# A change to a kernel

A Trainium2 kernel in Tile for eight cores. Each change is traced through the code before it is run; then its result is given, and at the end why.

## The inputs

From the reference program:

~~~python
D_MODEL = 1024
BATCH = 1
SEQ = 1024
DEPTH = 1
CHUNK = 64
D_MIX = D_MODEL
HEAD_DIM = 64
SGU_WIDTH = D_MIX // 4
SGU_HEADS = SGU_WIDTH // HEAD_DIM
SGU_BLOCK = 128
S5_WIDTH = D_MIX // 4
S5_GROUP = 16
S5_N_GROUPS = S5_WIDTH // S5_GROUP
S5_STATE = 64
S5_DT_MIN = 0.001
S5_DT_MAX = 0.1
ATTN_WIDTH = D_MIX // 2
ATTN_HEADS = ATTN_WIDTH // HEAD_DIM
BAND_CHUNKS = 9
BAND = BAND_CHUNKS * CHUNK
MAX_REL = 256
IN_COLS = 2 * SGU_WIDTH + S5_WIDTH + 3 * ATTN_WIDTH
OUT_NORM_GROUP = 64
N_EXPERT_GROUPS = 4
EXPERTS_PER_GROUP = 4
N_EXPERTS = N_EXPERT_GROUPS * EXPERTS_PER_GROUP
TOP_K = 2
D_EXPERT = D_MODEL // 4
EPS = 1e-6
NEG_INF = -1e30
kernel_name = "hybrid_chunk_causal_parallel_heads_hmoe"
~~~

## The kernel

This version passes the check below. Parts that the changes do not touch are left out, as marked.

~~~python
import ml_dtypes
import numpy as np
import concourse.bass as bass
from concourse import mybir
from concourse.libnrt import CoreAddress, get_dma_mask_from_physical, logical_to_physical_core_id
DEBUG = False
G8 = [list(range(8))]
BF = mybir.dt.bfloat16
F16 = mybir.dt.float16
F32 = mybir.dt.float32
U32 = mybir.dt.uint32
A = mybir.AluOpType
ACT = mybir.ActivationFunctionType
X = mybir.AxisListType.X
EPS = 1e-6
def input_shard_spec():
    c8 = ("core_a", "core_b", "hbm")
    c4 = ("core_a", "core_b")
    s = {"rel_bias": (None, c8, None)}
    for k in ("s5_lambda_re", "s5_lambda_im"):
        s[k] = (None, c8, None)
    s["s5_log_dt"] = (None, c8)
# ... lines 23 to 28 left out
def _const_table():
    t = np.zeros((128, 1280), np.float32)
    i = np.arange(128)
    t[:, 0:128] = np.eye(128)
    t[:, 128:256] = np.eye(128)[::-1]
    t[:, 256:384] = (i[:, None] <= i[None, :])
    t[:, 384:640] = np.arange(256)[None, :]
    for e in range(4):
        t[e, 640 + 128 * e:640 + 128 * (e + 1)] = 1.0
    t[:, 1152:1156] = np.arange(4)[None, :] * 64.0 - 1.0
    t[:, 1156] = 1.0
    return t.astype(ml_dtypes.bfloat16)
def kernel(tc, ins, outs):
    nc = tc.nc
    out = outs[0]
    V, S, T, GP, SP = nc.vector, nc.scalar, nc.tensor, nc.gpsimd, nc.sync
    def dbg(name, ap, dtype=None):
        if DEBUG:
            d = nc.dram_tensor("dbg_" + name, list(ap.shape), dtype or ap.dtype)
            GP.dma_start(out=d[tuple(slice(None) for _ in ap.shape)], in_=ap)
    from contextlib import ExitStack
    with ExitStack() as es:
        E = mybir.EngineType
        es.enter_context(tc.manual_schedule(engines={E.SP, E.PE, E.DVE, E.Activation, E.Pool}))
        pool = es.enter_context(tc.tile_pool(name="sb", bufs=1))
        work = es.enter_context(tc.tile_pool(name="wk", bufs=2))
        psum = es.enter_context(tc.tile_pool(name="ps", bufs=1, space=bass.MemoryType.PSUM))
        def one(shape, dt, name="pone"):
            return psum.tile(shape, dt, name=name, tag="one", bufs=4)
        def big(shape, dt, name="pbig"):
            return psum.tile(shape, dt, name=name, tag="big", bufs=2)
        def sb(shape, dt, name, tag=None):
            return pool.tile(shape, dt, name=name, tag=tag or name)
        cst = sb([128, 1280], BF, "cst")
        ct = nc.inline_tensor(_const_table(), name="ctab")
        ident, J, UT, iota = cst[:, 0:128], cst[:, 128:256], cst[:, 256:384], cst[:, 384:640]
# ... lines 65 to 67 left out
        pid = SP.partition_id()
        xown = sb([128, 1024], BF, "xown")
        SP.dma_start(out=xown[:], in_=ins["x"][0, bass.ds(pid * 128, 128), :])
        S.dma_start(out=cst[:, 0:256], in_=ct[:, 0:256])
        S.dma_start(out=rows[0:8, :], in_=ins["norm_mix"][0].rearrange("(k p) -> k p", p=128))
        S.dma_start(out=rows[8:16, :], in_=ins["norm_ffn"][0].rearrange("(k p) -> k p", p=128))
        GP.dma_start(out=s5p[:, 0:1], in_=ins["s5_lambda_re"][0].rearrange("g p -> (g p)").unsqueeze(1))
        GP.dma_start(out=s5p[:, 1:2], in_=ins["s5_lambda_im"][0].rearrange("g p -> (g p)").unsqueeze(1))
        for g in range(2):
            GP.dma_start(out=s5p[64 * g:64 * g + 64, 2:3], in_=ins["s5_log_dt"][0, g:g + 1].partition_broadcast(64))
        erow = sb([1, 1024], BF, "erow", "uv")
        GP.dma_start(out=erow[:, 0:384], in_=ins["rel_bias"][0, 0:1, 129:513])
        w_in = ins["w_in"]
        wraw = sb([128, 8, 224], BF, "wraw")
# ... lines 82 to 84 left out
        def bcast_row(eng, name, ap, n):
            t = sb([128, n], BF, name)
            eng.dma_start(out=t[:], in_=ap.partition_broadcast(128))
            return t
# ... lines 89 to 96 left out
        def rsqrt_(ap):
            n = ap.free_size()
            GP.tensor_tensor(out=ap, in0=ap, in1=nhalf[:, 0:n].rearrange("p (a b) -> p a b", a=ap.shape[1])
                             if len(ap.shape) == 3 else nhalf[:, 0:n], op=A.pow)
# ... lines 101 to 105 left out
        xoT = xs[:, 0:1024].rearrange("p (k t) -> p k t", t=128)
# ... lines 107 to 110 left out
        S.activation(out=junk[:], in_=xown[:], func=ACT.Square, accum_out=xsf[:, 512:513])
        V.tensor_copy(out=xoT[:], in_=pt[:])
# ... lines 113 to 120 left out
        edram = nc.dram_tensor("edram", [1, 1024], BF)
        H = sb([128, 640], BF, "H")
        eap = edram[:, :]
        V.tensor_copy(out=erow[:, 384:1024], in_=erow[:, 383:384].broadcast_to([1, 640]))
        GP.dma_start(out=edram[:, :], in_=erow[:])
# ... lines 126 to 160 left out
        def ld(n):
            for _ in range(n):
                if loads:
                    dst, src = loads.pop(0)
                    SP.dma_start(out=dst, in_=src, allow_slow_non_contiguous=True)
        wout = sb([128, 8, 1024], BF, "wout")
# ... lines 167 to 179 left out
        for e in range(4):
            paced.append((wd[e][:], ins["w_down"][0, e].rearrange("(k p) f -> p k f", p=128)))
        def pace(eng, n=1):
            for _ in range(n):
                if paced:
                    dst, src = paced.pop(0)
                    eng.memset(dst[0:1, 0, 0:1], 0.0)
                    SP.dma_start(out=dst, in_=src)
# ... lines 188 to 190 left out
        V.tensor_copy(out=gT[:], in_=pg[:])
        xog = sb([128, 8, 128], F16, "xog", "late")
        PR = sb([128, 2, 9], F32, "PR")
        GP.memset(PR[:, 0, 0:1], 1.0)
        GP.memset(PR[:, 1, 0:1], 0.0)
        SE = sb([128, 2, 8, 2, 16], F32, "SE")
        OE = sb([128, 2, 9, 2, 16], F32, "OE")
        BE = sb([128, 2, 2, 16], F32, "BE")
        GP.memset(SE[:], 0.0)
        GP.memset(OE[:], 0.0)
        GP.memset(BE[:], 0.0)
        Z = [sb([128, 2, 192], F32, "Za"), sb([128, 2, 192], F32, "Zb")]
        GP.memset(Z[0][:, :, 0:64], 0.0)
        GP.memset(Z[1][:, :, 0:64], 0.0)
        TM = sb([128, 2, 4, 32], F32, "TM")
        GP.memset(TM[:], 0.0)
        Vt = sb([128, 8, 65], F16, "Vt")
        GP.memset(Vt[:, :, 64:65], 1.0)
        GP.tensor_tensor(out=xog[:], in0=xoT[:], in1=gT[:, 0:8].unsqueeze(2).broadcast_to([128, 8, 128]), op=A.mult)
        vown, rown = sb([128, 1], F32, "vown"), sb([128, 1], F32, "rown")
        GP.tensor_scalar(out=vown[:], in0=xsf[:, 512:513], scalar1=1.0 / 1024, scalar2=EPS, op0=A.mult, op1=A.add)
        GP.tensor_tensor(out=rown[:], in0=vown[:], in1=nhalf[:, 0:1], op=A.pow)
        vx = sb([128, 8], F32, "vx")
        rstd = sb([128, 8], F32, "rstd")
        GP.tensor_scalar(out=vx[:].unsqueeze(2), in0=xgf[:, :, 512:513], scalar1=1.0 / 1024, scalar2=EPS, op0=A.mult, op1=A.add)
        GP.tensor_tensor(out=rstd[:], in0=vx[:], in1=nhalf[:, 0:8], op=A.pow)
        pf = sb([128, 4], F32, "pf")
        V.tensor_copy(out=pf[:, 0:3], in_=s5p[:, 0:3])
        sc = sb([128, 24], F32, "sc")
        def c1(j):
            return sc[:, j:j + 1]
        RM = 12582912.0
        P1 = 6.28125
        P2 = float(2 * np.pi - 6.28125)
        LIM = 3.1415925
        S.activation(out=c1(0), in_=pf[:, 2:3], func=ACT.Exp)
        V.tensor_tensor(out=c1(1), in0=pf[:, 0:1], in1=c1(0), op=A.mult)
        whi = sb([128, 8, 224], F16, "whi")
        wlo = sb([128, 8, 128], BF, "wlo")
        for k in range(8):
            S.activation(out=whi[:, k, :], in_=wraw[:, k, :], func=ACT.Copy, scale=gT[:, k:k + 1])
        S.activation(out=c1(3), in_=c1(1), func=ACT.Exp)
        V.tensor_tensor(out=c1(4), in0=pf[:, 1:2], in1=c1(0), op=A.mult)
        V.tensor_scalar(out=c1(5), in0=c1(4), scalar1=float(np.pi / 2), scalar2=None, op0=A.add)
        V.tensor_scalar(out=sc[:, 13:15], in0=sc[:, 4:6], scalar1=float(1 / (2 * np.pi)), scalar2=RM, op0=A.mult, op1=A.add)
        V.tensor_scalar(out=sc[:, 13:15], in0=sc[:, 13:15], scalar1=-RM, scalar2=None, op0=A.add)
        V.scalar_tensor_tensor(out=sc[:, 4:6], in0=sc[:, 13:15], scalar=-P1, in1=sc[:, 4:6], op0=A.mult, op1=A.add)
        V.scalar_tensor_tensor(out=sc[:, 4:6], in0=sc[:, 13:15], scalar=-P2, in1=sc[:, 4:6], op0=A.mult, op1=A.add)
        V.tensor_scalar(out=sc[:, 4:6], in0=sc[:, 4:6], scalar1=-LIM, scalar2=LIM, op0=A.max, op1=A.min)
        S.activation(out=sc[:, 6:8], in_=sc[:, 4:6], func=ACT.Sin)
        for k in range(8):
            V.scalar_tensor_tensor(out=wlo[:, k, :], in0=wraw[:, k, 0:128], scalar=gT[:, k:k + 1],
                                   in1=whi[:, k, 0:128], op0=A.mult, op1=A.subtract)
        qkg = sb([128, 64], F32, "qkg")
        V.scalar_tensor_tensor(out=qkg[:], in0=qg[:], scalar=0.125, in1=kg[:], op0=A.mult, op1=A.mult)
        V.tensor_tensor(out=c1(9), in0=pf[:, 0:1], in1=pf[:, 0:1], op=A.mult)
        V.scalar_tensor_tensor(out=c1(9), in0=pf[:, 1:2], scalar=pf[:, 1:2], in1=c1(9), op0=A.mult, op1=A.add)
        V.reciprocal(out=c1(9), in_=c1(9))
        V.tensor_scalar(out=c1(10), in0=pf[:, 1:2], scalar1=-1.0, scalar2=None, op0=A.mult)
        id16 = sb([128, 128], F16, "id16")
        V.tensor_copy(out=id16[:], in_=ident)
        idf = sb([128, 128], F32, "idf")
        V.tensor_copy(out=idf[:], in_=ident)
        V.tensor_tensor(out=PR[:, 0, 1:2], in0=c1(7), in1=c1(3), op=A.mult)
        V.tensor_tensor(out=PR[:, 1, 1:2], in0=c1(6), in1=c1(3), op=A.mult)
        ctmp = sb([128, 2, 16], F32, "ctmp")
        def cmul(dre, dim, are, aim, bre, bim, n):
            t = ctmp[:, 0, 0:n]
            u = ctmp[:, 1, 0:n]
            V.tensor_scalar(out=t, in0=aim, scalar1=bim, scalar2=-1.0, op0=A.mult, op1=A.mult)
            V.tensor_scalar(out=u, in0=aim, scalar1=bre, scalar2=None, op0=A.mult)
            V.scalar_tensor_tensor(out=dre, in0=are, scalar=bre, in1=t, op0=A.mult, op1=A.add)
            V.scalar_tensor_tensor(out=dim, in0=are, scalar=bim, in1=u, op0=A.mult, op1=A.add)
        V.tensor_scalar(out=c1(8), in0=PR[:, 0, 1:2], scalar1=-1.0, scalar2=None, op0=A.add)
        cmul(c1(11), c1(12), c1(8), PR[:, 1, 1:2], pf[:, 0:1], c1(10), 1)
        V.tensor_scalar(out=sc[:, 11:13], in0=sc[:, 11:13], scalar1=c1(9), scalar2=None, op0=A.mult)
        Bb = sb([128, 2, 16], F32, "Bb")
# ... lines 268 to 272 left out
        t2 = sb([128, 9, 16], F32, "t2")
        def cexp(dst, pw, n, b, qs=(0, 1)):
            for q in qs:
                p0 = pw[:, q, :].unsqueeze(2).broadcast_to([128, n, 16])
                p1 = pw[:, 1 - q, :].unsqueeze(2).broadcast_to([128, n, 16])
                GP.tensor_tensor(out=t1[:, 0:n, :], in0=p0, in1=b[:, 0, :].unsqueeze(1).broadcast_to([128, n, 16]), op=A.mult)
                GP.tensor_tensor(out=t2[:, 0:n, :], in0=p1, in1=b[:, 1, :].unsqueeze(1).broadcast_to([128, n, 16]), op=A.mult)
                for g in range(2):
                    ps = slice(64 * g, 64 * g + 64)
                    GP.tensor_tensor(out=dst[ps, q, :, g, :], in0=t1[ps, 0:n, :], in1=t2[ps, 0:n, :],
                                     op=A.subtract if q == 0 else A.add)
        PRv = sb([128, 2, 8], F32, "PRv")
        for l in range(8):
            V.tensor_copy(out=PRv[:, :, 7 - l:8 - l], in_=PR[:, :, l:l + 1])
        def be():
            for g in range(2):
                ps = slice(64 * g, 64 * g + 64)
                GP.tensor_copy(out=BE[ps, 0, g, :], in_=Bb[ps, 0, :])
                GP.tensor_scalar(out=BE[ps, 1, g, :], in0=Bb[ps, 1, :], scalar1=-1.0, scalar2=None, op0=A.mult)
        qk = sb([128, 8, 384], F16, "qk")
        QKT = sb([128, 3, 1024], F16, "QKT")
        zs = sb([128, 8, 32], F32, "zs")
        Uc = sb([128, 8, 32], F32, "Uc")
        zq_, rq_ = {}, {}
        def proj(b):
            z = one([128, 2, 224], F32, "z")
            for u in range(2):
                i = 2 * b + u
                for k in range(8):
                    lhsT = xg[:, i, 128 * k:128 * (k + 1)]
                    T.matmul(z[:, u, :], lhsT=lhsT, rhs=whi[:, k, :], start=(k == 0), stop=False)
                    T.matmul(z[:, u, 0:128], lhsT=lhsT, rhs=wlo[:, k, :], start=False, stop=(k == 7))
            zq = work.tile([128, 2, 128], F32, name="zq")
            V.tensor_copy(out=zq[:], in_=z[:, :, 0:128])
            sq = work.tile([128, 4, 64], F32, name="sq")
            S.activation(out=sq[:].rearrange("p (u h) d -> p u (h d)", u=2), in_=z[:, :, 0:128], func=ACT.Square)
            ss = work.tile([128, 4], F32, name="ss")
            V.tensor_reduce(out=ss[:], in_=sq[:], axis=X, op=A.add)
            ev = work.tile([128, 2], F32, name="ev")
            V.tensor_scalar(out=ev[:], in0=vx[:, 2 * b:2 * b + 2], scalar1=EPS, scalar2=None, op0=A.mult)
            rq = work.tile([128, 2, 2], F32, name="rq")
            V.scalar_tensor_tensor(out=rq[:], in0=ss[:].rearrange("p (u h) -> p u h", h=2), scalar=1.0 / 64,
                                   in1=ev[:].unsqueeze(2).broadcast_to([128, 2, 2]), op0=A.mult, op1=A.add)
            rsqrt_(rq[:])
            for u in range(2):
                i = 2 * b + u
                S.activation(out=zs[:, i, :], in_=z[:, u, 192:224], func=ACT.Copy, scale=rstd[:, i:i + 1])
                SP.dma_start(out=Uc[16 * i:16 * (i + 1), :, :], in_=zs[:, i, :])
                S.activation(out=Vt[:, i, 0:64], in_=z[:, u, 128:192], func=ACT.Copy, scale=rstd[:, i:i + 1])
            zq_[b], rq_[b] = zq, rq
        def projB(b):
            zq, rq = zq_[b], rq_[b]
            qn = work.tile([128, 2, 2, 64], F32, name="qn")
            V.tensor_tensor(out=qn[:], in0=zq[:].rearrange("p u (h d) -> p u h d", d=64),
                            in1=rq[:].unsqueeze(3).broadcast_to([128, 2, 2, 64]), op=A.mult)
            V.tensor_tensor(out=qn[:, :, 0, :], in0=qn[:, :, 0, :], in1=qkg[:].unsqueeze(1).broadcast_to([128, 2, 64]), op=A.mult)
            dst = qk[:, 2 * b:2 * b + 2, :].rearrange("p u (a d) -> p u a d", d=64)
            V.tensor_copy(out=dst[:, :, 0, :], in_=qn[:, :, 0, :])
            V.tensor_copy(out=dst[:, :, 2:4, :], in_=qn[:, :, 1:2, :].broadcast_to([128, 2, 2, 64]))
            V.tensor_tensor(out=dst[:, :, 1, :], in0=qn[:, :, 0, :], in1=dst[:, :, 0, :], op=A.subtract)
            V.tensor_tensor(out=dst[:, :, 4:6, :], in0=qn[:, :, 1:2, :].broadcast_to([128, 2, 2, 64]),
                            in1=dst[:, :, 2:4, :], op=A.subtract)
        def projT(b):
            for u in range(2):
                i = 2 * b + u
                pq = one([128, 3, 128], F16, "pq")
                for a in range(3):
                    T.transpose(pq[:, a, :], qk[:, i, 128 * a:128 * (a + 1)], id16[:])
                S.copy(out=QKT[:, :, 128 * i:128 * (i + 1)], in_=pq[:])
        def oe():
            GP.tensor_scalar(out=OEn[:], in0=OE[:, 1, 1:9, :, :], scalar1=-1.0, scalar2=None, op0=A.mult)
        s5cf = sb([128, 2, 16], F32, "s5cf")
        OEn = sb([128, 8, 2, 16], F32, "OEn")
        AK = sb([128, 3, 7], F32, "AK")
        def ak(k):
            are, aim = AK[:, 0, k - 1:k], AK[:, 1, k - 1:k]
            V.tensor_scalar(out=ctmp[:, 0, 0:1], in0=aim, scalar1=aim, scalar2=-1.0, op0=A.mult, op1=A.mult)
            V.tensor_scalar(out=AK[:, 1, k:k + 1], in0=aim, scalar1=are, scalar2=2.0, op0=A.mult, op1=A.mult)
            V.scalar_tensor_tensor(out=AK[:, 0, k:k + 1], in0=are, scalar=are, in1=ctmp[:, 0, 0:1], op0=A.mult, op1=A.add)
        def aks():
            V.tensor_copy(out=AK[:, 0:2, 0:1], in_=PR[:, :, 8:9])
            for k in range(1, 7):
                ak(k)
            V.tensor_scalar(out=AK[:, 2, :], in0=AK[:, 1, :], scalar1=-1.0, scalar2=None, op0=A.mult)
        ST = sb([128, 2, 2, 128], F32, "ST")
        KT = sb([32, 8, 32], F32, "KT")
        s5df = sb([32, 1], F32, "s5df")
        U = sb([128, 2, 128], F32, "U")
        zt = sb([128, 2, 128], F32, "zt")
        done = []
        def gen_s5():
            for q in range(2):
                pst = one([128, 2, 128], F32, "pst")
                for hf in range(2):
                    T.transpose(pst[:, hf, :], SE[:, q, 4 * hf:4 * hf + 4, :, :].rearrange("p s g h -> p (s g h)"), idf[:])
                S.copy(out=ST[:, q, :, :], in_=pst[:])
            pu = one([128, 2, 128], F32, "pu")
# ... lines 370 to 373 left out
            yield
            px = one([128, 2, 128], F32, "px")
            for q in range(2):
                for hf in range(2):
                    T.matmul(px[:, q, :], lhsT=ST[:, q, hf, :], rhs=U[:, hf, :], start=(hf == 0), stop=(hf == 1))
            yield
            V.tensor_copy(out=Z[0][:, :, 64:192], in_=px[:])
            for k in range(7):
                a_, b_ = Z[k % 2], Z[(k + 1) % 2]
                d = 1 << k
                V.scalar_tensor_tensor(out=zt[:], in0=a_[:, :, 64 - d:192 - d], scalar=AK[:, 0, k:k + 1], in1=a_[:, :, 64:192],
                                       op0=A.mult, op1=A.add)
                V.scalar_tensor_tensor(out=b_[:, 0, 64:192], in0=a_[:, 1, 64 - d:192 - d], scalar=AK[:, 2, k:k + 1],
                                       in1=zt[:, 0, :], op0=A.mult, op1=A.add)
                V.scalar_tensor_tensor(out=b_[:, 1, 64:192], in0=a_[:, 0, 64 - d:192 - d], scalar=AK[:, 1, k:k + 1],
                                       in1=zt[:, 1, :], op0=A.mult, op1=A.add)
                if k % 2 == 0:
                    yield
            while not done:
                yield
            Hs = Z[1]
            py = one([128, 2, 128], F32, "py")
            for ht in range(2):
                T.matmul(py[:, ht, :], lhsT=TM[:, 0].rearrange("p t c -> p (t c)"), rhs=U[:, ht, :], start=True, stop=False)
                if ht == 1:
                    T.matmul(py[:, ht, :], lhsT=TM[:, 1].rearrange("p t c -> p (t c)"), rhs=U[:, 0, :], start=False, stop=False)
                T.matmul(py[:, ht, :], lhsT=OE[:, 0, 1 + 4 * ht:5 + 4 * ht].rearrange("p t g h -> p (t g h)"),
                         rhs=Hs[:, 0, 63:191], start=False, stop=False)
                T.matmul(py[:, ht, :], lhsT=OEn[:, 4 * ht:4 * ht + 4].rearrange("p t g h -> p (t g h)"),
                         rhs=Hs[:, 1, 63:191], start=False, stop=True)
            yield
            pyf = py[:].rearrange("p a b -> p (a b)")
            S.activation(out=y2[:], in_=pyf, func=ACT.Square)
            S.activation(out=yr[:], in_=pyf, func=ACT.Copy, scale=0.5)
            yield
            V.tensor_scalar(out=y2[:], in0=y2[:], scalar1=0.044715, scalar2=1.0, op0=A.mult, op1=A.add)
            V.tensor_tensor(out=y2[:], in0=y2[:], in1=yr[:], op=A.mult)
            yield
            S.activation(out=y2[:], in_=y2[:], func=ACT.Tanh, scale=2 * 0.7978845608028654)
            yield
            V.scalar_tensor_tensor(out=yg[:].rearrange("p a b -> p (a b)"), in0=y2[:], scalar=1.0, in1=yr[:], op0=A.add, op1=A.mult)
# ... lines 415 to 419 left out
            S.copy(out=ysend[:], in_=pyt[:].rearrange("p a (b c) -> p (a b) c", c=32))
            with tc.collective(replica_groups=G8, shared_outs=[yrecv[:]], sems=1) as cc:
                inc = cc.remote_dma_broadcast_einops(yrecv[:], ysend[:], remote_sem=cc.sems[0],
                                                     rearrange="R (S c) t f -> S (c t) R f", sizes={"t": 8})
                cc.wait_inc(cc.sems[0], inc, acquire=[yrecv[:]])
            dbg("yrecv", yrecv[:])
        def gen_s5w():
            yield from gen_oe()
            pk = one([32, 8, 32], F32, "pk")
            for q in range(2):
                T.matmul(pk[:].rearrange("p l c -> p (l c)"), lhsT=BE[:, q, :, :].rearrange("p g h -> p (g h)"),
                         rhs=OE[:, q, 0:8, :, :].rearrange("p l g h -> p (l g h)"), start=(q == 0), stop=(q == 1))
            yield
            S.copy(out=KT[:], in_=pk[:])
            yield
            V.scalar_tensor_tensor(out=KT[:, 0, :], in0=idf[0:32, 0:32], scalar=s5df[:], in1=KT[:, 0, :], op0=A.mult, op1=A.add)
            for s_ in range(4):
                ps = slice(32 * s_, 32 * s_ + 32)
                GP.tensor_copy(out=TM[ps, 0, s_:4, :], in_=KT[:, 0:4 - s_, :])
                GP.tensor_copy(out=TM[ps, 1, :, :], in_=KT[:, 4 - s_:8 - s_, :])
                if s_ % 2:
                    yield
            done.append(1)
        def gen_oe():
            GP.tensor_copy(out=s5cf[:], in_=s5c[:])
            GP.tensor_copy(out=s5df[:], in_=s5d[:])
            cexp(OE, PR, 9, s5cf, (0,))
            yield
            cexp(OE, PR, 9, s5cf, (1,))
            yield
            oe()
            yield
# ... lines 452 to 455 left out
        yrecv = sb([128, 8, 32], F32, "yrecv")
        oall = sb([128, 1024], F16, "oall")
        def gen_norm(src, dst, gain, scale, nm):
            sq_ = sb([128, 4, 64], F32, nm + "sq", "gnsq")
            S.activation(out=sq_[:].rearrange("p g d -> p (g d)"), in_=src, func=ACT.Square)
            yield
            r_ = sb([128, 4], F32, nm + "r")
            V.tensor_reduce(out=r_[:], in_=sq_[:], axis=X, op=A.add)
            V.tensor_scalar(out=r_[:], in0=r_[:], scalar1=scale * scale / 64, scalar2=EPS, op0=A.mult, op1=A.add)
            rsqrt_(r_[:])
            yield
            yield
            if scale != 1.0:
                V.tensor_scalar(out=r_[:], in0=r_[:], scalar1=scale, scalar2=None, op0=A.mult)
            for h in range(4):
                V.scalar_tensor_tensor(out=dst[:, 64 * h:64 * (h + 1)], in0=src[:, 64 * h:64 * (h + 1)], scalar=r_[:, h:h + 1],
                                       in1=gain[:, 64 * h:64 * (h + 1)], op0=A.mult, op1=A.mult)
# ... lines 473 to 477 left out
        oa = sb([128, 256], F32, "oa")
        def sgu_a():
            psg = one([128, 512], F32, "psg")
            for k in range(8):
                T.matmul(psg[:], lhsT=xog[:, k, :], rhs=wsgu[:, k, :], start=(k == 0), stop=(k == 7))
            S.activation(out=uv[:], in_=psg[:], func=ACT.Gelu_apprx_tanh, scale=rown[:])
            S.activation(out=junk[:, 0:256], in_=uv[:, 256:512], func=ACT.Square, accum_out=vst[:, 0:1])
        def gen_sgu():
            V.tensor_scalar(out=vst[:, 1:2], in0=vst[:, 0:1], scalar1=1.0 / 256, scalar2=EPS, op0=A.mult, op1=A.add)
            rsqrt_(vst[:, 1:2])
            pws = one([128, 4, 128], BF, "pws")
            for h in range(4):
                T.transpose(pws[:, h, :], sguw[:, h, :], ident)
            yield
            S.copy(out=wsT[:], in_=pws[:])
            GP.memset(wsT[64:128, :, 0:64], 0.0)
            pb = one([128, 4], BF, "pb")
            T.transpose(pb[:], sgub_r[:], ident[0:4, 0:4])
            yield
            V.tensor_copy(out=sgb[:], in_=pb[:])
            V.scalar_tensor_tensor(out=vn[:], in0=uv[:, 256:512], scalar=vst[:, 1:2], in1=sgun[:], op0=A.mult, op1=A.mult)
            yield
            pv = one([128, 256], F32, "pv")
            for h in range(4):
                T.matmul(pv[:, 64 * h:64 * (h + 1)], lhsT=wsT[:, h, :], rhs=vn[:, 64 * h:64 * (h + 1)], start=True, stop=True)
            yield
            for h in range(4):
                V.scalar_tensor_tensor(out=oa[:, 64 * h:64 * (h + 1)], in0=pv[:, 64 * h:64 * (h + 1)], scalar=sgb[:, h:h + 1],
                                       in1=uv[:, 64 * h:64 * (h + 1)], op0=A.add, op1=A.mult)
            yield from gen_norm(oa[:], oall[:, 0:256], onorm[:, 0:256], 1.0, "oa")
            yield
            yield from gen_ot(0)
        oT = sb([128, 8, 128], F16, "oT")
        def gen_ot(c):
            pot = one([128, 2, 128], F16, "pot")
            for k in range(2):
                T.transpose(pot[:, k, :], oall[:, 256 * c + 128 * k:256 * c + 128 * (k + 1)], id16[:])
            yield
            S.copy(out=oT[:, 2 * c:2 * c + 2, :], in_=pot[:])
        wrh = sb([128, 8, 20], BF, "wrh")
        wrl = sb([128, 8, 20], BF, "wrl")
        Ms = sb([128, 20], F32, "Ms")
        Mg = sb([128, 8, 20], F32, "Mg")
        Mh = sb([128, 8, 20], F16, "Mh")
        Ml = sb([128, 8, 20], BF, "Ml")
# ... lines 523 to 551 left out
        def att_s(i):
            j0 = max(0, i - 4)
            nb = i - j0 + 1
            nk = nb * 128
            ps = big([128, 1024], F32, "psS")
            for c0 in range(0, nk, 512):
                c1_ = min(nk, c0 + 512)
                ks = slice(j0 * 128 + c0, j0 * 128 + c1_)
                T.matmul(ps[:, c0:c1_], lhsT=QKT[:, 0, 128 * i:128 * (i + 1)], rhs=QKT[:, 1, ks], start=True, stop=False)
                T.matmul(ps[:, c0:c1_], lhsT=QKT[:, 0, 128 * i:128 * (i + 1)], rhs=QKT[:, 2, ks], start=False, stop=False)
                for c in range(c0, c1_, 128):
                    b = 4 - (nb - 1) + c // 128
                    T.matmul(ps[:, c:c + 128], lhsT=H[:, 512 - 128 * b:640 - 128 * b], rhs=J, start=False, stop=(c + 128 == c1_))
            nm = work.tile([128, 1], F32, name="nm")
            V.tensor_reduce(out=nm[:], in_=ps[:, 0:nk], axis=X, op=A.max, negate=True)
            pe = work.tile([128, 640], F16, name="pe")
            S.activation(out=pe[:, 0:nk], in_=ps[:, 0:nk], func=ACT.Exp, bias=nm[:])
            pe_[i] = pe
        def att_o(i):
            half, u = divmod(i, 4)
            j0 = max(0, i - 4)
            nb = i - j0 + 1
            ppt = one([128, 5, 128], F16, "ppt")
            for c in range(nb):
                T.transpose(ppt[:, c, :], pe_[i][:, 128 * c:128 * (c + 1)], id16[:])
            PT = work.tile([128, 5, 128], F16, name="PT")
            if i % 2:
                S.copy(out=PT[:, 0:nb, :], in_=ppt[:, 0:nb, :])
            else:
                V.tensor_copy(out=PT[:, 0:nb, :], in_=ppt[:, 0:nb, :])
            PT_[i] = PT
        def att_v(i):
            half, u = divmod(i, 4)
            j0 = max(0, i - 4)
            nb = i - j0 + 1
            PT = PT_[i]
            if u == 0:
                po_[half] = one([128, 4, 65], F32, "po")
            for c in range(nb):
                T.matmul(po_[half][:, u, :], lhsT=PT[:, c, :], rhs=Vt[:, j0 + c, :], start=(c == 0), stop=(c == nb - 1))
        def gen_attn(half):
            of = work.tile([128, 4, 65], F32, name="of")
            V.tensor_copy(out=of[:], in_=po_[half][:])
            osq = work.tile([128, 4, 65], F32, name="osq")
            S.activation(out=osq[:], in_=po_[half][:], func=ACT.Square)
            yield
            oss = work.tile([128, 4], F32, name="oss")
            V.tensor_reduce(out=oss[:], in_=osq[:, :, 0:64], axis=X, op=A.add)
            es2 = work.tile([128, 4], F32, name="es2")
# ... lines 601 to 608 left out
        yflat = yrecv[:].rearrange("p r c -> p (r c)")
        def gen_glu():
            pgt = one([128, 2, 128], F32, "pgt")
            for k in range(2):
                T.transpose(pgt[:, k, :], yflat[:, 128 * k:128 * (k + 1)], idf[:])
            yield
            yT = sb([128, 2, 128], F16, "yT")
            V.tensor_copy(out=yT[:], in_=pgt[:])
            yield
            pgl = one([128, 256], F32, "pgl")
            for k in range(2):
                T.matmul(pgl[:], lhsT=yT[:, k, :], rhs=gluw[:, k, :], start=(k == 0), stop=False)
            T.matmul(pgl[:], lhsT=UT[0:1, :], rhs=glub[:], start=False, stop=True)
            yield
            th = sb([128, 256], F32, "th")
            S.activation(out=th[:], in_=pgl[:], func=ACT.Tanh, scale=0.5)
            yield
            ob = sb([128, 256], F32, "ob")
            V.scalar_tensor_tensor(out=ob[:], in0=th[:], scalar=1.0, in1=yflat, op0=A.add, op1=A.mult)
            yield from gen_norm(ob[:], oall[:, 256:512], onorm[:, 256:512], 0.5, "ob")
            yield
            yield from gen_ot(1)
        def x2_start():
            for k in range(8):
                T.matmul(plg[:], lhsT=xoT[:, k, :], rhs=wrh[:, k, :], start=(k == 0), stop=False)
                T.matmul(plg[:], lhsT=xoT[:, k, :], rhs=wrl[:, k, :], start=False, stop=False)
            for n in range(2):
                cs = slice(512 * n, 512 * (n + 1))
                T.matmul(x2p[:, cs], lhsT=ident, rhs=xown[:, cs], start=True, stop=False)
        def x2_own(k0):
            for k in range(k0, k0 + 2):
                for n in range(2):
                    cs = slice(512 * n, 512 * (n + 1))
                    T.matmul(x2p[:, cs], lhsT=oT[:, k, :], rhs=wout[:, k, cs], start=False, stop=False)
        tasks = []
        def bg(n=1):
            for _ in range(n):
                for g_ in list(tasks):
                    try:
                        next(g_)
                    except StopIteration:
                        tasks.remove(g_)
        def drain():
            while tasks:
                bg()
        warm = big([128, 512], F32, "warm")
        for _ in range(16):
            T.matmul(warm[:], lhsT=ident, rhs=xown[:, 0:512], start=True, stop=True)
        proj(0)
        proj(1)
        cexp(SE, PRv, 8, Bb, (0,))
        projB(0)
        projT(0)
        ld(4)
        proj(2)
        sgu_a()
        projB(1)
        projT(1)
        cexp(SE, PRv, 8, Bb, (1,))
        GP.memset(H[0:64, 0:64], -1e30)
        GP.memset(H[64:128, 576:640], -1e30)
        ld(2)
        proj(3)
        ld(100)
        projB(2)
        att_s(0)
        projT(2)
        be()
        projB(3)
        aks()
        tasks += [gen_s5w()]
        att_s(1)
        projT(3)
        att_o(0)
        tasks += [gen_s5()]
        bg()
        for i in range(2, 8):
            att_s(i)
            bg()
            att_o(i - 1)
            bg()
            att_v(i - 2)
            bg()
            pace(GP, 2 if i < 4 else 1)
            if i == 3:
                tasks.append(gen_sgu())
            if i == 5:
                tasks.append(gen_attn(0))
            if i == 6:
                tasks.append(gen_fold())
        att_o(7)
        bg()
        att_v(6)
# ... lines 702 to 704 left out
        for _ in an:
            bg()
        drain()
        dbg("osend", osend[:])
        orecv = sb([128, 8, 64], F16, "orecv")
        with tc.collective(replica_groups=G8, shared_outs=[orecv[:]], sems=1) as cc:
            inc = cc.remote_dma_broadcast_einops(orecv[:], osend[:], remote_sem=cc.sems[0], rearrange="R p S f -> S p R f")
            cc.wait_inc(cc.sems[0], inc, acquire=[orecv[:]])
        x2p = big([128, 1024], F32, "x2p")
        plg = one([128, 20], F32, "plg")
        x2_start()
        x2_own(0)
        oflat = orecv[:].rearrange("p r c -> p (r c)")
        pot2 = one([128, 4, 128], F16, "pot2")
        for k in range(4):
            T.transpose(pot2[:, k, :], oflat[:, 128 * k:128 * (k + 1)], id16[:])
        V.tensor_copy(out=oT[:, 4:8, :], in_=pot2[:])
        x2_own(4)
        x2_own(6)
        for _ in gen_glu():
            pass
        dbg("oall", oall[:, 0:512])
        dbg("orecv", orecv[:])
        def lgk(k):
            T.matmul(plg[:], lhsT=oT[:, k, :], rhs=Mh[:, k, :], start=False, stop=False)
            T.matmul(plg[:], lhsT=oT[:, k, :], rhs=Ml[:, k, :], start=False, stop=(k == 3))
        for k in (0, 1, 4, 5, 6, 7, 2, 3):
            lgk(k)
        for n in range(2):
            cs = slice(512 * n, 512 * (n + 1))
            for k in range(2, 4):
                T.matmul(x2p[:, cs], lhsT=oT[:, k, :], rhs=wout[:, k, cs], start=False, stop=(k == 3))
        pace(GP, 20)
        late = sb([128, 8192], BF, "late")
        x2 = late[:, 0:2048].bitcast(F32)
        ss2 = sb([128, 4], F32, "ss2")
        for n in range(2):
            cs = slice(512 * n, 512 * (n + 1))
            S.activation(out=x2[:, cs], in_=x2p[:, cs], func=ACT.Square, accum_out=ss2[:, n:n + 1])
        V.tensor_tensor(out=ss2[:, 2:3], in0=ss2[:, 0:1], in1=ss2[:, 1:2], op=A.add)
        V.tensor_scalar(out=ss2[:, 3:4], in0=ss2[:, 2:3], scalar1=1.0 / 1024, scalar2=EPS, op0=A.mult, op1=A.add)
        rsqrt_(ss2[:, 3:4])
        r2 = ss2[:, 3:4]
        hb = sb([128, 1024], BF, "hb", "late2")
        for n in range(2):
            cs = slice(512 * n, 512 * (n + 1))
            S.activation(out=hb[:, cs], in_=x2p[:, cs], func=ACT.Copy, scale=r2)
        lg = sb([128, 20], F32, "lg")
        V.scalar_tensor_tensor(out=lg[:], in0=plg[:], scalar=r2, in1=rb[:], op0=A.mult, op1=A.add)
        dbg("lg", lg[:])
        g8 = sb([128, 2, 8], F32, "g8")
        GP.memset(g8[:], -3e38)
        V.tensor_copy(out=g8[:, 0, 0:4], in_=lg[:, 0:4])
# ... lines 758 to 760 left out
        V.max(out=mx[:, 0, :], in_=g8[:, 0, :])
        V.max_index(out=ix[:, 0, :], in_max=mx[:, 0, :], in_values=g8[:, 0, :])
        V.tensor_copy(out=ixf[:, 0, :], in_=ix[:, 0, :])
        oh = sb([128, 4], BF, "oh")
        V.tensor_scalar(out=oh[:], in0=iota[:, 0:4], scalar1=ixf[:, 0, 0:1], scalar2=None, op0=A.is_equal)
# ... lines 766 to 768 left out
        V.tensor_scalar(out=rt[:, 0:1], in0=mx[:, 0, 0:1], scalar1=-1.0, scalar2=None, op0=A.mult)
        S.activation(out=rt[:, 8:12], in_=lg[:, 0:4], func=ACT.Exp, bias=rt[:, 0:1], accum_out=rt[:, 1:2])
        et = sb([128, 4, 4], F32, "et")
        V.tensor_tensor(out=et[:], in0=lg[:, 4:20].rearrange("p (g e) -> p e g", e=4),
                        in1=oh[:].unsqueeze(1).broadcast_to([128, 4, 4]), op=A.mult)
        sl = sb([128, 4], F32, "sl")
        V.tensor_tensor(out=sl[:], in0=pc[:], in1=goff, op=A.add)
        V.tensor_reduce(out=g8[:, 1, 0:4], in_=et[:], axis=X, op=A.add)
        V.tensor_tensor(out=sl[:], in0=sl[:], in1=oh[:], op=A.mult)
        V.max(out=mx[:, 1, :], in_=g8[:, 1, :])
        slot = sb([128, 1], F32, "slot")
        V.tensor_reduce(out=slot[:], in_=sl[:], axis=X, op=A.add)
        V.max_index(out=ix[:, 1, :], in_max=mx[:, 1, :], in_values=g8[:, 1, :])
        Pm = sb([128, 256], BF, "Pm")
        V.tensor_scalar(out=Pm[:], in0=iota, scalar1=slot[:], scalar2=None, op0=A.is_equal)
        V.tensor_tensor(out=rt[:, 2:3], in0=mx[:, 1, 1:2], in1=mx[:, 1, 0:1], op=A.subtract)
        S.activation(out=rt[:, 3:4], in_=rt[:, 2:3], func=ACT.Exp)
        V.tensor_copy(out=ixf[:, 1, :], in_=ix[:, 1, :])
# ... lines 787 to 811 left out
        pgs = one([4, 8, 32], F32, "pgs")
        T.matmul(pgs[:].rearrange("p a b -> p (a b)"), lhsT=gates[:], rhs=Pm[:], start=True, stop=True)
        V.tensor_copy(out=hs[0:4, :, 8, :], in_=pgs[:])
        hr = late[:, 2048:4352].rearrange("p (a b c) -> p a b c", a=8, b=9)
        with tc.collective(replica_groups=G8, shared_outs=[hr[:]], sems=1) as cc:
            inc = cc.remote_dma_broadcast_einops(hr[:], hs[:], remote_sem=cc.sems[0], rearrange="R p S d c -> S p R d c")
            cc.wait_inc(cc.sems[0], inc, acquire=[hr[:]])
        dbg("hr", hr[:])
        V.tensor_copy(out=x2[:], in_=x2p[:])
        dbg("x2", x2[:])
        ppp = one([128, 2, 128], BF, "ppp")
        Pv = Pm[:].rearrange("p (s a c) -> p a s c", a=2, c=16)
        Pr = sb([128, 2, 8, 16], BF, "Pr")
        V.tensor_copy(out=Pr[:], in_=Pv)
        for a in range(2):
            T.transpose(ppp[:, a, :], Pr[:, a].rearrange("p s c -> p (s c)"), ident)
        PTm = sb([128, 2, 128], BF, "PTm")
        V.tensor_copy(out=PTm[:], in_=ppp[:])
        gbc = sb([128, 4, 256], BF, "gbc")
        HT = sb([128, 4, 2, 256], BF, "HT", "qk")
        for e in range(4):
# ... lines 833 to 846 left out
            sg = work.tile([128, 2, 256], BF, name="sg")
# ... lines 848 to 897 left out
~~~

## The check

Each version is built for the chip and then run in the instruction-level simulator with its race detector on. The run must end, and the outputs must be finite and agree with the reference within bounds. A version can fail by a data race, a semaphore race, a deadlock, NaN or inf, wrong values, a read of memory that it has not written, or a refusal by the build. The simulator fills memory that was never written with NaN and refuses most reads of bytes that still belong to an earlier tile. Tile gives a tile its slot at its first write; tiles of one tag take their slots in the order in which the code first writes them, while other ready work may be reordered; a deadlock over slots is found when the kernel is built.

## Change 1, to the kernel above

~~~diff
--- before.py
+++ after.py
@@ -75,6 +75,8 @@
         GP.dma_start(out=s5p[:, 1:2], in_=ins["s5_lambda_im"][0].rearrange("g p -> (g p)").unsqueeze(1))
         for g in range(2):
             GP.dma_start(out=s5p[64 * g:64 * g + 64, 2:3], in_=ins["s5_log_dt"][0, g:g + 1].partition_broadcast(64))
+        crow = sb([128, 128], BF, "crow", "Pm")
+        GP.dma_start(out=crow[:], in_=ct[:, 384:512])
         erow = sb([1, 1024], BF, "erow", "uv")
         GP.dma_start(out=erow[:, 0:384], in_=ins["rel_bias"][0, 0:1, 129:513])
         w_in = ins["w_in"]
@@ -199,9 +201,8 @@
         GP.memset(SE[:], 0.0)
         GP.memset(OE[:], 0.0)
         GP.memset(BE[:], 0.0)
-        Z = [sb([128, 2, 192], F32, "Za"), sb([128, 2, 192], F32, "Zb")]
-        GP.memset(Z[0][:, :, 0:64], 0.0)
-        GP.memset(Z[1][:, :, 0:64], 0.0)
+        Hs = sb([128, 2, 129], F32, "Hs")
+        GP.memset(Hs[:, :, 0:1], 0.0)
         TM = sb([128, 2, 4, 32], F32, "TM")
         GP.memset(TM[:], 0.0)
         Vt = sb([128, 8, 65], F16, "Vt")
@@ -230,7 +231,10 @@
         for k in range(8):
             S.activation(out=whi[:, k, :], in_=wraw[:, k, :], func=ACT.Copy, scale=gT[:, k:k + 1])
         S.activation(out=c1(3), in_=c1(1), func=ACT.Exp)
+        rdec = sb([128, 1], F32, "rdec")
+        S.activation(out=rdec[:], in_=c1(1), func=ACT.Exp, scale=8.0)
         V.tensor_tensor(out=c1(4), in0=pf[:, 1:2], in1=c1(0), op=A.mult)
+        V.tensor_copy(out=c1(16), in_=c1(4))
         V.tensor_scalar(out=c1(5), in0=c1(4), scalar1=float(np.pi / 2), scalar2=None, op0=A.add)
         V.tensor_scalar(out=sc[:, 13:15], in0=sc[:, 4:6], scalar1=float(1 / (2 * np.pi)), scalar2=RM, op0=A.mult, op1=A.add)
         V.tensor_scalar(out=sc[:, 13:15], in0=sc[:, 13:15], scalar1=-RM, scalar2=None, op0=A.add)
@@ -293,7 +297,7 @@
         QKT = sb([128, 3, 1024], F16, "QKT")
         zs = sb([128, 8, 32], F32, "zs")
         Uc = sb([128, 8, 32], F32, "Uc")
-        zq_, rq_ = {}, {}
+        z_, zq_, rq_ = {}, {}, {}
         def proj(b):
             z = one([128, 2, 224], F32, "z")
             for u in range(2):
@@ -302,6 +306,9 @@
                     lhsT = xg[:, i, 128 * k:128 * (k + 1)]
                     T.matmul(z[:, u, :], lhsT=lhsT, rhs=whi[:, k, :], start=(k == 0), stop=False)
                     T.matmul(z[:, u, 0:128], lhsT=lhsT, rhs=wlo[:, k, :], start=False, stop=(k == 7))
+            z_[b] = z
+        def projA(b):
+            z = z_[b]
             zq = work.tile([128, 2, 128], F32, name="zq")
             V.tensor_copy(out=zq[:], in_=z[:, :, 0:128])
             sq = work.tile([128, 4, 64], F32, name="sq")
@@ -343,22 +350,27 @@
             GP.tensor_scalar(out=OEn[:], in0=OE[:, 1, 1:9, :, :], scalar1=-1.0, scalar2=None, op0=A.mult)
         s5cf = sb([128, 2, 16], F32, "s5cf")
         OEn = sb([128, 8, 2, 16], F32, "OEn")
-        AK = sb([128, 3, 7], F32, "AK")
-        def ak(k):
-            are, aim = AK[:, 0, k - 1:k], AK[:, 1, k - 1:k]
-            V.tensor_scalar(out=ctmp[:, 0, 0:1], in0=aim, scalar1=aim, scalar2=-1.0, op0=A.mult, op1=A.mult)
-            V.tensor_scalar(out=AK[:, 1, k:k + 1], in0=aim, scalar1=are, scalar2=2.0, op0=A.mult, op1=A.mult)
-            V.scalar_tensor_tensor(out=AK[:, 0, k:k + 1], in0=are, scalar=are, in1=ctmp[:, 0, 0:1], op0=A.mult, op1=A.add)
-        def aks():
-            V.tensor_copy(out=AK[:, 0:2, 0:1], in_=PR[:, :, 8:9])
-            for k in range(1, 7):
-                ak(k)
-            V.tensor_scalar(out=AK[:, 2, :], in0=AK[:, 1, :], scalar1=-1.0, scalar2=None, op0=A.mult)
+        CS = sb([128, 2, 128], F32, "CS")
+        SN = sb([128, 2, 128], F32, "SN")
+        def gen_phasors():
+            V.tensor_scalar(out=c1(17), in0=c1(16), scalar1=float(8 / (2 * np.pi)), scalar2=None, op0=A.mult)
+            V.tensor_scalar(out=c1(18), in0=c1(17), scalar1=RM, scalar2=None, op0=A.add)
+            V.tensor_scalar(out=c1(18), in0=c1(18), scalar1=-RM, scalar2=None, op0=A.add)
+            V.tensor_tensor(out=c1(17), in0=c1(17), in1=c1(18), op=A.subtract)
+            tu = sb([128, 2, 128], F32, "tu", "Zb")
+            tk = sb([128, 2, 128], F32, "tk", "zt")
+            V.tensor_scalar(out=tu[:, 0, :], in0=crow[:], scalar1=c1(17), scalar2=0.25, op0=A.mult, op1=A.add)
+            V.tensor_scalar(out=tu[:, 1, :], in0=crow[:], scalar1=c1(17), scalar2=None, op0=A.mult)
+            V.tensor_scalar(out=tk[:], in0=tu[:], scalar1=RM, scalar2=None, op0=A.add)
+            V.tensor_scalar(out=tk[:], in0=tk[:], scalar1=-RM, scalar2=None, op0=A.add)
+            V.tensor_tensor(out=tu[:], in0=tu[:], in1=tk[:], op=A.subtract)
+            S.activation(out=CS[:], in_=tu[:], func=ACT.Sin, scale=6.283185)
+            V.tensor_copy(out=SN[:, 0, :], in_=CS[:, 1, :])
+            V.tensor_scalar(out=SN[:, 1, :], in0=CS[:, 1, :], scalar1=-1.0, scalar2=None, op0=A.mult)
         ST = sb([128, 2, 2, 128], F32, "ST")
         KT = sb([32, 8, 32], F32, "KT")
         s5df = sb([32, 1], F32, "s5df")
         U = sb([128, 2, 128], F32, "U")
-        zt = sb([128, 2, 128], F32, "zt")
         done = []
         def gen_s5():
             for q in range(2):
@@ -377,30 +389,35 @@
                 for hf in range(2):
                     T.matmul(px[:, q, :], lhsT=ST[:, q, hf, :], rhs=U[:, hf, :], start=(hf == 0), stop=(hf == 1))
             yield
-            V.tensor_copy(out=Z[0][:, :, 64:192], in_=px[:])
-            for k in range(7):
-                a_, b_ = Z[k % 2], Z[(k + 1) % 2]
-                d = 1 << k
-                V.scalar_tensor_tensor(out=zt[:], in0=a_[:, :, 64 - d:192 - d], scalar=AK[:, 0, k:k + 1], in1=a_[:, :, 64:192],
-                                       op0=A.mult, op1=A.add)
-                V.scalar_tensor_tensor(out=b_[:, 0, 64:192], in0=a_[:, 1, 64 - d:192 - d], scalar=AK[:, 2, k:k + 1],
-                                       in1=zt[:, 0, :], op0=A.mult, op1=A.add)
-                V.scalar_tensor_tensor(out=b_[:, 1, 64:192], in0=a_[:, 0, 64 - d:192 - d], scalar=AK[:, 1, k:k + 1],
-                                       in1=zt[:, 1, :], op0=A.mult, op1=A.add)
-                if k % 2 == 0:
-                    yield
+            za = sb([128, 2, 128], F32, "za", "zt")
+            zb = sb([128, 2, 128], F32, "zb", "Zb")
+            cos2 = CS[:, 0:1, :].broadcast_to([128, 2, 128])
+            V.tensor_tensor(out=za[:], in0=px[:], in1=cos2, op=A.mult)
+            V.tensor_tensor(out=zb[:, 0, :], in0=px[:, 1, :], in1=SN[:, 0, :], op=A.mult)
+            V.tensor_tensor(out=zb[:, 1, :], in0=px[:, 0, :], in1=SN[:, 1, :], op=A.mult)
+            V.tensor_tensor(out=za[:], in0=za[:], in1=zb[:], op=A.add)
+            yield
+            rb_ = rdec[:].broadcast_to([128, 128])
+            for q in range(2):
+                V.tensor_tensor_scan(out=zb[:, q, :], data0=rb_, data1=za[:, q, :], initial=0.0, op0=A.mult, op1=A.add)
+            yield
+            V.tensor_tensor(out=za[:], in0=zb[:], in1=cos2, op=A.mult)
+            zc = sb([128, 2, 128], F32, "zc", "ob")
+            V.tensor_tensor(out=zc[:, 0, :], in0=zb[:, 1, :], in1=SN[:, 1, :], op=A.mult)
+            V.tensor_tensor(out=zc[:, 1, :], in0=zb[:, 0, :], in1=SN[:, 0, :], op=A.mult)
+            V.tensor_tensor(out=Hs[:, :, 1:129], in0=za[:], in1=zc[:], op=A.add)
+            yield
             while not done:
                 yield
-            Hs = Z[1]
             py = one([128, 2, 128], F32, "py")
             for ht in range(2):
                 T.matmul(py[:, ht, :], lhsT=TM[:, 0].rearrange("p t c -> p (t c)"), rhs=U[:, ht, :], start=True, stop=False)
                 if ht == 1:
                     T.matmul(py[:, ht, :], lhsT=TM[:, 1].rearrange("p t c -> p (t c)"), rhs=U[:, 0, :], start=False, stop=False)
                 T.matmul(py[:, ht, :], lhsT=OE[:, 0, 1 + 4 * ht:5 + 4 * ht].rearrange("p t g h -> p (t g h)"),
-                         rhs=Hs[:, 0, 63:191], start=False, stop=False)
+                         rhs=Hs[:, 0, 0:128], start=False, stop=False)
                 T.matmul(py[:, ht, :], lhsT=OEn[:, 4 * ht:4 * ht + 4].rearrange("p t g h -> p (t g h)"),
-                         rhs=Hs[:, 1, 63:191], start=False, stop=True)
+                         rhs=Hs[:, 1, 0:128], start=False, stop=True)
             yield
             pyf = py[:].rearrange("p a b -> p (a b)")
             S.activation(out=y2[:], in_=pyf, func=ACT.Square)
@@ -422,7 +439,9 @@
                 inc = cc.remote_dma_broadcast_einops(yrecv[:], ysend[:], remote_sem=cc.sems[0],
                                                      rearrange="R (S c) t f -> S (c t) R f", sizes={"t": 8})
                 cc.wait_inc(cc.sems[0], inc, acquire=[yrecv[:]])
-            dbg("yrecv", yrecv[:])
+            for _ in range(6):
+                yield
+            yield from gen_glu()
         def gen_s5w():
             yield from gen_oe()
             pk = one([32, 8, 32], F32, "pk")
@@ -628,18 +647,6 @@
             yield from gen_norm(ob[:], oall[:, 256:512], onorm[:, 256:512], 0.5, "ob")
             yield
             yield from gen_ot(1)
-        def x2_start():
-            for k in range(8):
-                T.matmul(plg[:], lhsT=xoT[:, k, :], rhs=wrh[:, k, :], start=(k == 0), stop=False)
-                T.matmul(plg[:], lhsT=xoT[:, k, :], rhs=wrl[:, k, :], start=False, stop=False)
-            for n in range(2):
-                cs = slice(512 * n, 512 * (n + 1))
-                T.matmul(x2p[:, cs], lhsT=ident, rhs=xown[:, cs], start=True, stop=False)
-        def x2_own(k0):
-            for k in range(k0, k0 + 2):
-                for n in range(2):
-                    cs = slice(512 * n, 512 * (n + 1))
-                    T.matmul(x2p[:, cs], lhsT=oT[:, k, :], rhs=wout[:, k, cs], start=False, stop=False)
         tasks = []
         def bg(n=1):
             for _ in range(n):
@@ -656,31 +663,34 @@
             T.matmul(warm[:], lhsT=ident, rhs=xown[:, 0:512], start=True, stop=True)
         proj(0)
         proj(1)
-        cexp(SE, PRv, 8, Bb, (0,))
+        projA(0)
+        gen_phasors()
+        proj(2)
+        projA(1)
+        sgu_a()
         projB(0)
         projT(0)
         ld(4)
-        proj(2)
-        sgu_a()
+        cexp(SE, PRv, 8, Bb, (0,))
+        proj(3)
+        projA(2)
         projB(1)
         projT(1)
-        cexp(SE, PRv, 8, Bb, (1,))
         GP.memset(H[0:64, 0:64], -1e30)
         GP.memset(H[64:128, 576:640], -1e30)
+        att_s(0)
         ld(2)
-        proj(3)
+        projA(3)
+        projB(2)
+        cexp(SE, PRv, 8, Bb, (1,))
+        projT(2)
         ld(100)
-        projB(2)
-        att_s(0)
-        projT(2)
+        att_s(1)
+        projB(3)
+        att_o(0)
+        projT(3)
         be()
-        projB(3)
-        aks()
-        tasks += [gen_s5w()]
-        att_s(1)
-        projT(3)
-        att_o(0)
-        tasks += [gen_s5()]
+        tasks += [gen_s5w(), gen_s5()]
         bg()
         for i in range(2, 8):
             att_s(i)
@@ -689,7 +699,7 @@
             bg()
             att_v(i - 2)
             bg()
-            pace(GP, 2 if i < 4 else 1)
+            pace(GP, 2)
             if i == 3:
                 tasks.append(gen_sgu())
             if i == 5:
@@ -710,37 +720,35 @@
         with tc.collective(replica_groups=G8, shared_outs=[orecv[:]], sems=1) as cc:
             inc = cc.remote_dma_broadcast_einops(orecv[:], osend[:], remote_sem=cc.sems[0], rearrange="R p S f -> S p R f")
             cc.wait_inc(cc.sems[0], inc, acquire=[orecv[:]])
-        x2p = big([128, 1024], F32, "x2p")
+        x2p = [big([128, 512], F32, "x2p0"), big([128, 512], F32, "x2p1")]
         plg = one([128, 20], F32, "plg")
-        x2_start()
-        x2_own(0)
+        for k in range(8):
+            T.matmul(plg[:], lhsT=xoT[:, k, :], rhs=wrh[:, k, :], start=(k == 0), stop=False)
+            T.matmul(plg[:], lhsT=xoT[:, k, :], rhs=wrl[:, k, :], start=False, stop=False)
+        for n in range(2):
+            cs = slice(512 * n, 512 * (n + 1))
+            T.matmul(x2p[n][:], lhsT=ident, rhs=xown[:, cs], start=True, stop=False)
+            for k in range(4):
+                T.matmul(x2p[n][:], lhsT=oT[:, k, :], rhs=wout[:, k, cs], start=False, stop=False)
         oflat = orecv[:].rearrange("p r c -> p (r c)")
         pot2 = one([128, 4, 128], F16, "pot2")
         for k in range(4):
             T.transpose(pot2[:, k, :], oflat[:, 128 * k:128 * (k + 1)], id16[:])
         V.tensor_copy(out=oT[:, 4:8, :], in_=pot2[:])
-        x2_own(4)
-        x2_own(6)
-        for _ in gen_glu():
-            pass
-        dbg("oall", oall[:, 0:512])
-        dbg("orecv", orecv[:])
-        def lgk(k):
-            T.matmul(plg[:], lhsT=oT[:, k, :], rhs=Mh[:, k, :], start=False, stop=False)
-            T.matmul(plg[:], lhsT=oT[:, k, :], rhs=Ml[:, k, :], start=False, stop=(k == 3))
-        for k in (0, 1, 4, 5, 6, 7, 2, 3):
-            lgk(k)
         for n in range(2):
             cs = slice(512 * n, 512 * (n + 1))
-            for k in range(2, 4):
-                T.matmul(x2p[:, cs], lhsT=oT[:, k, :], rhs=wout[:, k, cs], start=False, stop=(k == 3))
+            for k in range(4, 8):
+                T.matmul(x2p[n][:], lhsT=oT[:, k, :], rhs=wout[:, k, cs], start=False, stop=(k == 7))
+        for k in range(8):
+            T.matmul(plg[:], lhsT=oT[:, k, :], rhs=Mh[:, k, :], start=False, stop=False)
+            T.matmul(plg[:], lhsT=oT[:, k, :], rhs=Ml[:, k, :], start=False, stop=(k == 7))
         pace(GP, 20)
         late = sb([128, 8192], BF, "late")
         x2 = late[:, 0:2048].bitcast(F32)
         ss2 = sb([128, 4], F32, "ss2")
         for n in range(2):
             cs = slice(512 * n, 512 * (n + 1))
-            S.activation(out=x2[:, cs], in_=x2p[:, cs], func=ACT.Square, accum_out=ss2[:, n:n + 1])
+            S.activation(out=x2[:, cs], in_=x2p[n][:], func=ACT.Square, accum_out=ss2[:, n:n + 1])
         V.tensor_tensor(out=ss2[:, 2:3], in0=ss2[:, 0:1], in1=ss2[:, 1:2], op=A.add)
         V.tensor_scalar(out=ss2[:, 3:4], in0=ss2[:, 2:3], scalar1=1.0 / 1024, scalar2=EPS, op0=A.mult, op1=A.add)
         rsqrt_(ss2[:, 3:4])
@@ -748,7 +756,7 @@
         hb = sb([128, 1024], BF, "hb", "late2")
         for n in range(2):
             cs = slice(512 * n, 512 * (n + 1))
-            S.activation(out=hb[:, cs], in_=x2p[:, cs], func=ACT.Copy, scale=r2)
+            S.activation(out=hb[:, cs], in_=x2p[n][:], func=ACT.Copy, scale=r2)
         lg = sb([128, 20], F32, "lg")
         V.scalar_tensor_tensor(out=lg[:], in0=plg[:], scalar=r2, in1=rb[:], op0=A.mult, op1=A.add)
         dbg("lg", lg[:])
@@ -817,7 +825,8 @@
             inc = cc.remote_dma_broadcast_einops(hr[:], hs[:], remote_sem=cc.sems[0], rearrange="R p S d c -> S p R d c")
             cc.wait_inc(cc.sems[0], inc, acquire=[hr[:]])
         dbg("hr", hr[:])
-        V.tensor_copy(out=x2[:], in_=x2p[:])
+        for n in range(2):
+            V.tensor_copy(out=x2[:, 512 * n:512 * (n + 1)], in_=x2p[n][:])
         dbg("x2", x2[:])
         ppp = one([128, 2, 128], BF, "ppp")
         Pv = Pm[:].rearrange("p (s a c) -> p a s c", a=2, c=16)
~~~

### Trace

1. The hunks in order.
   - `crow` [128,128] BF, tag `Pm`, by GP DMA from `ct[:, 384:512]`.
   - `Z` is replaced by `Hs` [128,2,129], column 0 zeroed.
   - `rdec` and `c1(16)` are new.
   - `proj` is split into `proj` and `projA`, through `z_`.
   - `AK`/`aks` become `CS`, `SN` and `gen_phasors`, with `tu` on tag `Zb` and `tk` on tag `zt`.
   - `gen_s5` uses a rotate, scan, rotate sequence in `za`, `zb`, `zc` (tags `zt`, `Zb`, `ob`), and `py` reads `Hs[..., 0:128]`.
   - `gen_glu` moves to the tail of `gen_s5`, after six yields.
   - The main sequence is reordered, and `pace` is 2 each time.
   - `x2p` becomes two `big` tiles of [128,512], and the matmuls and readers follow.

2. `crow`: `t[:, 384:640]` holds 0..255, so the slice is 0..127 in each partition, exact in bf16. It is written before its reads in `gen_phasors`. `Pm` takes the slot much later, after those reads. Closed.

3. Is the recurrence the same? The old code scanned h[n] = a·h[n-1] + x[n] over 128 columns, with a = `PR[:, :, 8]`, the eighth power.
   - Magnitude: `rdec` = exp(8·`c1(1)`), and `c1(3)` = exp(`c1(1)`) is the one-step magnitude, so they agree.
   - Angle: `c1(16)` copies `c1(4)` before `sc[:, 4:6]` is reduced in place. `c1(17)` is 8·angle/2π less its nearest integer.
   - With turns t: `tu[:,0]` = n·t + 0.25 gives cosine after Sin, `tu[:,1]` gives sine. After the `RM` rounding |u| ≤ 0.5, and 6.283185·0.5 = 3.1415925, which equals `LIM`.

4. Signs. First rotation: `za` = px·cos, plus `zb[:,0]` = px1·sin and `zb[:,1]` = px0·(−sin). That is x·e^(−iθn).
   - Scan: state = rdec·state + za[n] from 0.
   - n=0: g0 = x0. n=1: g1 = r·x0 + x1·e^(−iθ). Times e^(iθ): a·x0 + x1, as required. n=127 follows by the same step.
   - Second rotation: `zc[:,0]` = g1·(−sin), `zc[:,1]` = g0·sin, which is e^(+iθn).
   - The old `Hs[:, 0, 63:191]` began one column before the data at 64, a zero. The new slice 0:128 begins at the zero column and ends at h[126]. They agree.

5. Precision: an angle of a few tens of turns carries about 2e-6 turns in fp32, so at n=127 about 2e-4 turns. The multiplication by the decay shrinks old terms as well. This does not look able to reach a wrong-value bound.

6. Operand legality. Each `tensor_tensor` on `px` has one PSUM input and one SBUF input, inside the Trainium skill's PSUM page rule of at most one PSUM tensor input for VectorE. The scan takes two SBUF inputs, both from partition 0, so the different-quadrant hazard does not arise. `rb_` is a step-0 view along the free dimension. GP touches no PSUM in the new lines.

7. Tags `Zb`, `zt`, `ob`. `tu` is last read by `S.activation(out=CS[:]...)` and `tk` by the subtraction on V. Both are issued before tasks begin, so `za` and `zb` wait only on older work. `zc` is last read by the `Hs` add. `ob` in `gen_glu` comes after, in the same generator. `zb` is overwritten by the scan only after the add read it, and Tile carries that dependency. Closed.

8. `projA` and the `one` slots (four). Writes run z0, z1, z2, psg, pq, pq, z3. Suppose z3 has to wait for z2's slot: the readers of z2 are in `projA(2)`, printed after `proj(3)`. Can that lock? PE waits at `proj(3)`. V and S reach `projA(2)` needing only z2's finished matmuls, and GP's `cexp` needs no later PE work. The slot frees; no cycle.
   - `work` has two buffers: `zq` of b=2 replaces b=0, whose last reader `projB(0)` is already issued. b=3 replaces b=1, read in `projB(1)`, issued earlier. Closed.

9. Attention order. `att_s(0)` and `att_s(1)` need `QKT` columns 0..255, from `projT(0)`, and the corner `H[0:64, 0:64]`, memset just before `att_s(0)`. `pe` takes two buffers for 0 and 1; `att_o(0)` is issued before `att_s(2)`. `Uc` and `Vt` are complete after `projA(3)`, before tasks start.

10. `sgu_a` now precedes `ld(4)`; before it followed. Does `wsgu` come from `loads`? The `wsgu` DMA and the contents of `loads` are in left-out lines, so the text does not settle it. If it were among the first four loads, the matmul would read unwritten bytes. Nothing printed places it there. `ld` feeds DMAs through `allow_slow_non_contiguous`, and this is an open risk, not a finding.

11. `gen_glu` among tasks. Counting `bg` calls from 0, `gen_s5w` sets `done` around call 7 and `gen_s5` writes `py` then. The collective comes near call 12 and `pgt` near call 18, give or take left-out yields.
   - Shared tag `gnsq`: `gen_sgu`, added after call 6, writes it near 11 and reduces it near 12. The glu norm comes near 22. The uses do not interleave.
   - PSUM near call 18: `po_[1]`, `pgt`, one from the partly unseen `gen_fold`, and `ppt` make four. `pgt` is released by the `yT` copy at the next call. No cycle shows.
   - `drain()` finishes every task before `x2p`, so `oT[:, 0:4]` is written before `range(4)` reads it, and `oT[:, 4:8]` by the `pot2` copy.

12. `x2p`: two `big` tiles of one bank each take both slots of that tag. The earlier `psS` tiles are read by `att_s(7)`, so they free. Each half starts with `start=True` in its own bank, and `stop` is at k=7. `plg` starts once and stops at k=7 of the second loop. All printed readers use `x2p[n][:]`.
   - Both slots now stay held until the copy into `x2`. A `big` tile used between would wait on V's later copy and could lock. The printed tiles there, `plg`, `pot2` and `pgs`, use `one`; lines 787 to 811 are left out. Not settled, and no printed line makes it.

13. `pace(GP, 2)` issues up to 12 entries instead of 8 in the loop. Most of their tags are in left-out lines. An entry on a still-read slot would hold GP; the printed lines do not show one.

14. Space: `CS`, `SN` and `Hs` add about 3 KiB; `Za`, part of `Zb` and `AK` give back about 2. Growth is near 1 KiB and the total cannot be formed.

15. Weighing: the arithmetic, tags and PSUM order traced all close. The riskiest visible access is `zb` in the scan on a slot that held `tu`, closed by the `CS` activation issued long before. What remains are unseen loads for `sgu_a` and unseen `big` users. The forecast is a pass, with moderate doubt on those two.

Verdict before the run: it passes the check (chance of passing: 68 in 100).

### Result

The version passed the check.

## Why change 1 passed

A near version deadlocked:

~~~text
concourse.bass_interp.DeadlockException: Deadlock detected!
Tile zq_509 (needed by I-510, InstTensorCopy from kernel.py::310) is waiting for a slot of tag 'zq' (without tag= or offset=, a tile's tag is its name) of pool 'wk' (bufs=2); all of that tag's slots are held by zq_384, zq_434.
If the tiles on a line above must be live at the same time, raise bufs= for their tag or give some of them another tag.
Core 0, ins I-512, InstActivation from kernel.py::312 deadlocked waiting for instruction I-510, InstTensorCopy from kernel.py::310 to complete in instruction I-512
[cut]
~~~

From that version to this one:

~~~diff
--- before.py
+++ after.py
@@ -298,5 +298,5 @@
         zs = sb([128, 8, 32], F32, "zs")
         Uc = sb([128, 8, 32], F32, "Uc")
-        zq_, rq_ = {}, {}
+        z_, zq_, rq_ = {}, {}, {}
         def proj(b):
             z = one([128, 2, 224], F32, "z")
@@ -307,4 +307,7 @@
                     T.matmul(z[:, u, :], lhsT=lhsT, rhs=whi[:, k, :], start=(k == 0), stop=False)
                     T.matmul(z[:, u, 0:128], lhsT=lhsT, rhs=wlo[:, k, :], start=False, stop=(k == 7))
+            z_[b] = z
+        def projA(b):
+            z = z_[b]
             zq = work.tile([128, 2, 128], F32, name="zq")
             V.tensor_copy(out=zq[:], in_=z[:, :, 0:128])
@@ -661,7 +664,9 @@
         proj(0)
         proj(1)
+        projA(0)
         gen_phasors()
+        proj(2)
+        projA(1)
         sgu_a()
-        proj(2)
         projB(0)
         projT(0)
@@ -669,4 +674,5 @@
         cexp(SE, PRv, 8, Bb, (0,))
         proj(3)
+        projA(2)
         projB(1)
         projT(1)
@@ -675,4 +681,5 @@
         att_s(0)
         ld(2)
+        projA(3)
         projB(2)
         cexp(SE, PRv, 8, Bb, (1,))
~~~

The place that broke in the near version is the pool `work`, built with `bufs=2`. The tile `zq` is first written by `V.tensor_copy(out=zq[:], in_=z[:, :, 0:128])` and last read in `projB(b)`.

In the near version that copy stood inside `proj(b)`, and the calls ran `proj(0)`, `proj(1)`, `gen_phasors()`, `sgu_a()`, `proj(2)`, `projB(0)`. The third `zq` therefore had to be written before `projB(0)` could free the first. The message names this: `zq_509`, needed by I-510, waits while `zq_384` and `zq_434` hold both slots. By position those are the tiles of `proj(0)` and `proj(1)` (likely; the message gives no b). I-510 is VectorE work, and the freeing reads in `projB(0)`, also VectorE work, stand behind it in the code.

Now `proj(b)` only fills `z`, and `projA(b)` writes `zq`. The order `projA(0)`, `projA(1)`, `projB(0)`, `projA(2)`, `projB(1)`, `projA(3)`, `projB(2)` keeps at most two `zq` alive; `rq` follows the same calls. PE still runs ahead through `z`, on the four `one` slots. The rule, from the message and the code: with two slots, and the write and the read on one engine whose order `tc.manual_schedule` fixes, as here, the third tile's first write must come after the last read of one of the two earlier tiles. The starting kernel kept it by calling `projB(0)` before `proj(2)`.

The trace in hindsight. Step 8 decided it: it tested the two `zq` buffers against `projB(0)` and `projB(1)`, the very slots that locked in the near version. It passed over `rq`, which is written in the same `projA(b)` and last read in the same `projB(b)`, and step 15 named the scan on `zb` as the riskiest access instead.

Steps 10, 11, 12 and 13 rested on left-out lines, and step 5's "few tens of turns" is a guess about inputs that are not printed. The pass settles, for the simulator, the open doubts: `sgu_a()` ahead of `ld(4)`, `big` users between `x2p` and its copy, and twelve paced entries. No run on a chip is shown.

To carry over. When calls that fill rotating tiles are moved ahead of the calls that read them, list first writes and last reads per tag and check that no more tiles than `bufs`, the new one counted, are alive at any first write.
